# A change to a kernel

A Trainium2 kernel in raw Bass. Each change is traced through the code before it is run; then its result is given, and at the end why.

## The inputs

From the reference program:

~~~python
D_MODEL = 1024
BATCH = 1
SEQ = 256
DEPTH = 2
GRID_W = 64
CTX_LEN = 256
N_MOD = 6
NORM_EPS = 1e-6
NEG_INF = -1e30
ROPE_BASE = 10000.0
Q_BLOCK = 128
A_HEAD_DIM = 64
A_HEADS = D_MODEL // (2 * A_HEAD_DIM)
A_WIDTH = A_HEADS * A_HEAD_DIM
WIN_ROWS_MAX = 8
WIN_COLS = 16
B_WIDTH = D_MODEL // 2
B_CONV = 31
C_WIDTH = D_MODEL // 2
C_CONV = 3
D_QK_DIM = 64
D_V_DIM = 2 * D_QK_DIM
D_HEADS = D_MODEL // (4 * D_QK_DIM)
D_QK_COLS = D_HEADS * 2 * D_QK_DIM
D_WIDTH = D_HEADS * D_V_DIM
EVEN_IN = 3 * A_WIDTH + 2 * B_WIDTH
EVEN_OUT = A_WIDTH + B_WIDTH
ODD_IN = 3 * C_WIDTH + 2 * D_QK_COLS + D_WIDTH
ODD_OUT = C_WIDTH + D_WIDTH
N_GROUPS = 4
EXPERTS_PER_GROUP = 8
N_EXPERTS = N_GROUPS * EXPERTS_PER_GROUP
TOP_K = 2
D_EXPERT = D_MODEL // 4
N_EVEN = (DEPTH + 1) // 2
N_ODD = DEPTH // 2
kernel_name = "hybrid_natten_conformer_shortconv_diffattn_hmoe_dit"
_drawn_inputs = setup_inputs
def setup_inputs(seed: int = 0) -> dict:
    key = jax.random.key(seed)
    ks = iter(jax.random.split(key, 32))
    def nrm(shape, scale):
        return jax.random.normal(next(ks), shape, jnp.float32) * scale
    return {
        "x": nrm((BATCH, SEQ, D_MODEL), 1.0),
        "c": nrm((BATCH, D_MODEL), 1.0),
        "ctx": nrm((BATCH, CTX_LEN, D_MODEL), 1.0),
        "c_ctx": nrm((D_MODEL,), 1.0),
        "w_mod": nrm((DEPTH, D_MODEL, N_MOD * D_MODEL), D_MODEL ** -0.5),
        "b_mod": nrm((DEPTH, N_MOD * D_MODEL), 0.02),
        "norm_mix": 1.0 + nrm((DEPTH, D_MODEL), 0.05),
        "norm_ffn": 1.0 + nrm((DEPTH, D_MODEL), 0.05),
        "norm_final": 1.0 + nrm((D_MODEL,), 0.05),
        "even_w_in": nrm((N_EVEN, D_MODEL, EVEN_IN), D_MODEL ** -0.5),
        "even_w_out": nrm((N_EVEN, EVEN_OUT, D_MODEL), EVEN_OUT ** -0.5),
        "even_rpb": nrm((N_EVEN, A_HEADS, 2 * WIN_ROWS_MAX - 1, 2 * WIN_COLS - 1), 0.02),
        "even_dw": nrm((N_EVEN, B_CONV, B_WIDTH), B_CONV ** -0.5),
        "even_dw_b": nrm((N_EVEN, B_WIDTH), 0.01),
        "even_ln_g": 1.0 + nrm((N_EVEN, B_WIDTH), 0.05),
        "even_ln_b": nrm((N_EVEN, B_WIDTH), 0.01),
        "odd_w_in": nrm((N_ODD, D_MODEL, ODD_IN), D_MODEL ** -0.5),
        "odd_w_out": nrm((N_ODD, ODD_OUT, D_MODEL), ODD_OUT ** -0.5),
        "odd_conv": nrm((N_ODD, C_CONV, C_WIDTH), C_CONV ** -0.5),
        "odd_lambda": nrm((N_ODD, 4, D_QK_DIM), 0.1),
        "odd_subln": 1.0 + nrm((N_ODD, D_V_DIM), 0.05),
        "moe_wg": nrm((DEPTH, D_MODEL, N_GROUPS), D_MODEL ** -0.5),
        "moe_bg": nrm((DEPTH, N_GROUPS), 0.01),
        "moe_we": nrm((DEPTH, D_MODEL, N_EXPERTS), D_MODEL ** -0.5),
        "moe_be": nrm((DEPTH, N_EXPERTS), 0.01),
        "moe_w1": nrm((DEPTH, N_EXPERTS, D_MODEL, D_EXPERT), D_MODEL ** -0.5),
        "moe_w3": nrm((DEPTH, N_EXPERTS, D_MODEL, D_EXPERT), D_MODEL ** -0.5),
        "moe_w2": nrm((DEPTH, N_EXPERTS, D_EXPERT, D_MODEL), D_EXPERT ** -0.5),
    }
def setup_inputs(seed=0):
    import zlib
    import numpy as np
    out = dict(_drawn_inputs(seed))
    spreads = {}
    factors = {'even_rpb': 3.094, 'odd_subln': 2.754}
    for name, (base, spread) in spreads.items():
        noise = np.random.default_rng([zlib.crc32(name.encode()), seed]).standard_normal(out[name].shape)
        drawn = base * np.exp(spread * noise) if base else spread * noise
        out[name] = jnp.asarray(drawn.astype(out[name].dtype))
    for name, factor in factors.items():
        out[name] = (out[name] * factor).astype(out[name].dtype)
    return out
~~~

## The kernel

This version passes the check below. Parts that the changes do not touch are left out, as marked.

~~~python
from contextlib import ExitStack
import numpy as np
import concourse.bass as bass
from concourse import mybir
F32 = mybir.dt.float32
I32 = mybir.dt.int32
F16 = mybir.dt.float16
ALU = mybir.AluOpType
ACT = mybir.ActivationFunctionType
AX = mybir.AxisListType
P = 128
D = 1024
SEQ = 256
CTX = 256
TOK = SEQ + CTX
# ... lines 16 to 19 left out
NEG = -1e30
# ... lines 21 to 23 left out
PAD = TAPS // 2
# ... lines 25 to 29 left out
BLK = 256
# ... lines 31 to 34 left out
NBLK = TOK // CAP
# ... lines 36 to 38 left out
C_ID, C_TRI, C_ONE, C_PLACE, C_IOTA, C_VAL, C_POW, C_OFF = 0, 128, 256, 384, 416, 480, 496, 528
# ... lines 40 to 42 left out
LATENT, CONTEXT = 0, 1
def constants():
# ... lines 45 to 62 left out
    inv = np.power(np.float32(10000.0), -np.arange(quarter, dtype=np.float32) / quarter).astype(np.float32)
    t = np.arange(SEQ)
    place = np.stack([t // GRID_W, t % GRID_W]).astype(np.float32)
    axis, half, f = (i % 64) // 32, (i % 32) // 16, i % 16
    ang = (place[axis] * inv[f][:, None]).astype(np.float32)
# ... lines 68 to 81 stand in the diff
CONV_HALVES = [(what, b, ft) for b in (0, 1) for what in ("cc", "cu", "cb") for ft in (0, 1)]
CONV_WITH = {-1: CONV_HALVES[0:2], 0: CONV_HALVES[2:4], 1: CONV_HALVES[4:6]}
CONV_WITH.update({n: CONV_HALVES[n + 4:n + 5] for n in range(2, 8)})
def psum_plan():
    jobs, placed = [], {}
# ... lines 87 to 92 stand in the diff
    def transposed(k, *tiles):
        for t in tiles:
            for a in (0, 1):
                add(("hT", k, t, a), "act" if a else "dve")
    def mixed(l, t):
# ... lines 98 to 120 left out
    for v in (1, 0):
        add(("mod", 0, v), "dve")
        add(("col", 0, v), "dve")
        add(("u", 0, 1 - v), "act")
    add(("g", 0, 0), "act")
    add(("shift rows",), "dve")
    add(("g", 0, 1), "act")
    add(("shift",), "dve")
# ... lines 129 to 153 stand in the diff
    add(("var",), "act")
    for t in (3, 2):
        mixed(0, t)
    add(("mod", 1, 2), "dve")
    mixed(0, 1)
# ... lines 159 to 167 left out
    def conv_halves(k):
        for what, b, ft in CONV_WITH[k]:
            add((what, b, ft), "act" if what == "cc" else "dve")
    stream(LATENT)
    for what, s in (("dq", CONTEXT), ("dk", None)):
        for b in (0, 1):
            for ft in (0, 1):
                add((what, b, ft), "act")
# ... lines 176 to 180 left out
    for v in SUMMED[1:]:
        add(("mod", 1, v), "dve")
# ... lines 183 to 186 left out
    add(("col", 1, 4), "dve")
    add(("col", 1, 3), "dve")
# ... lines 189 to 198 left out
        add(("DT", g), "act")
    mixed(1, 1)
    norm_and_logits(1, ())
    add(("rank", 1), "dve")
    add(("slots", 1, 0), "dve")
# ... lines 204 to 221 stand in the diff
    even = []
    for i in range(len(EVEN_BLOCKS)):
        even.append((("in0", i), 1))
        if i in MOD_BEHIND:
            even.append((("mod",) + MOD_BEHIND[i], 4))
    odd = []
    for i in range(len(ODD_BLOCKS)):
        odd.append((("in1", i), 1))
        if i in SUMMED_AFTER:
            odd.append((("mod1", SUMMED_AFTER[i]), 4))
    for name, slots in (("mod01", 4), even[0], ("mod00", 4), *even[1:], ("mod", 4 * len(MOD_ORDER)), (("mod1", 2), 4),
                        ("out0", 4), ("moe0", MOE_SLOTS[0]), *odd, ("out1", 4), ("moe1", MOE_SLOTS[1])):
        at[name] = n
        n += slots
    return at
def summed_slots(at):
    return {at["mod1", v] + k for v in SUMMED for k in range(4)}
# ... lines 239 to 245 left out
LATE_BANKS = {(1, 0): 0, (1, 1): 1, (0, 0): 2, (0, 1): 4}
# ... lines 247 to 260 left out
def trunk(nc, A):
    plan = psum_plan()
    at = slots_before()
    by_vector = summed_slots(at)
    ctx = ExitStack()
    with ctx:
# ... lines 267 to 270 left out
        X = sb("X", [P, 4, D])
        ring = sb("ring", [P, RING, SLOT])
        RH = sb("RH", [P, 4096])
        RT = sb("RT", [P, 4096])
        RAB = sb("RAB", [P, 4096])
        G = sb("G", [P, 2, D])
# ... lines 277 to 284 left out
        RM = sb("RM", [P, 2288])
        BIASF = sb("BIAS", [P, SLOT])
        PR = sb("PR", [P, 2, 512])
        chan = sb("chan", [P, 4, 40])
        cols = sb("cols", [P, 4, 2, 2, 4, 2])
        small = sb("small", [P, 216])
# ... lines 291 to 293 left out
        ps = ctx.enter_context(nc.psum_tensor("ps", [P, BANKS, 512], F32))
        ident = const[:, C_ID:C_ID + P]
# ... lines 296 to 298 left out
        QK = RH[:, :].rearrange("p (f t) -> p f t", f=8)
# ... lines 300 to 306 left out
        PTC = RM[:, 0:1024].rearrange("p (h k q) -> p h k q", h=2, k=2)
        PROBS = [PR[:, :, :], G[:, 0, :].rearrange("p (h k) -> p h k", h=2), G[:, 1, :].rearrange("p (h k) -> p h k", h=2)]
# ... lines 309 to 313 left out
        Y = RAB[:, 2048:4096].rearrange("p (c t) -> p c t", c=4)
        DP = RAB[:, 2048:4096].rearrange("p (n k) -> p n k", n=4)
        Z = RM[:, :].rearrange("p (c s t) -> p c s t", c=4, s=2)
# ... lines 317 to 352 left out
        nmax = small[:, 64:96]
# ... lines 354 to 357 left out
        sums = small[:, 100:108]
# ... lines 359 to 394 left out
        psum_full = sem("psum_full")
        mod_summed = sem("mod_summed")
        act_drained = sem("act_drained")
# ... lines 398 to 473 left out
            last = NORM_ORDER[k][-1]
            drained(eng, "hT", k, last, 0)
            drained(eng, "hT", k, last, 1)
        first_bank, turned_bank = [(plan["slots", 1, 1]["bank"] + k) % BANKS for k in (1, 2)]
        block = ctx.enter_context(nc.Block())
# ... lines 479 to 484 stand in the diff
        def drained(eng, *name):
            job = plan[name]
            eng.wait_ge(act_drained if job["who"] == "act" else dve_drained, job["drained"])
        def spare_filled(l, n):
            return 32 * sum(n in SPARE[m].values() for m in range(l + 1))
# ... lines 490 to 504 left out
        def bias_row(eng, v):
            bias = A["b_mod"][1].rearrange("(v j n) -> v j n", j=4, n=BLK)
            for s in (LATENT, CONTEXT):
                eng.dma_start(modrow[s:P:32, v, :], bias[v]).then_inc(ld_bias1[v], 16)
# ... lines 509 to 535 left out
        def chained(eng, semaphore):
            count = [0]
            def step(ins, wait=True):
                count[0] += 1
                ins.then_inc(semaphore, 1)
                if wait:
                    eng.wait_ge(semaphore, count[0])
# ... lines 543 to 546 left out
        def _(sp):
# ... lines 548 to 580 left out
            def experts(l):
# ... lines 582 to 608 left out
                if l == 0:
# ... lines 610 to 612 left out
                    drained(sp, "OC", 3)
# ... lines 614 to 616 left out
                    drained(sp, "col", 1, 0)
# ... lines 618 to 678 left out
            sp.dma_start(X[:, 0:2, :], A["x"][0].rearrange("(t p) d -> p t d", p=P)).then_inc(ld_x, 16)
            sp.dma_start(X[:, 2:4, :], A["ctx"][0].rearrange("(t p) d -> p t d", p=P)).then_inc(ld_ctx, 16)
            modulation(0, (1,))
            for i, (_, _, b) in enumerate(EVEN_BLOCKS):
# ... lines 683 to 685 left out
                if i == 5:
                    drained(sp, "col", 0, 0)
# ... lines 688 to 697 left out
            drained(sp, "mod", 0, 2)
# ... lines 699 to 711 left out
            drained(sp, "mod", 0, 5)
# ... lines 713 to 729 left out
        def _(pe):
            order = iter(plan)
            used = [0]
            def open_bank(*name):
                assert next(order) == name, name
                for before in plan[name]["before"]:
                    drained(pe, *before)
                return bank_of(name)
# ... lines 738 to 775 left out
            def columns_of(l, v):
# ... lines 777 to 779 left out
                else:
                    drained(pe, "mod", l, v)
# ... lines 782 to 928 left out
            def experts(l):
                n0, base = EXPERTS * l, at[f"moe{l}"]
                def emptied(bank):
                    names = list(plan)[:plan["slots", l, 1]["n"] + 1]
                    drained(pe, *[n for n in names if plan[n]["bank"] <= bank < plan[n]["bank"] + plan[n]["wide"]][-1])
# ... lines 934 to 1014 left out
                def step(i, q, count):
                    T(*job_after(i, q, 1))
                    Hd(i, q - 1)
                    U(i, q)
                    if isinstance(i, int) and (i, q) == (LAST_GROUP, 1):
                        pe.wait_ge(late_ready, l + 1)
                    more(i, q, count)
                    used(i, q, (0, 1))
                    Dn(i, q - 1)
                    used(i, q - 1, (2,))
# ... lines 1025 to 1060 left out
                def late_results():
                    banks = {(t, h): open_bank("late", l, t, h) for t, h in LATE_BANKS}
# ... lines 1063 to 1105 left out
            modulation(0, 1, at["mod01"])
# ... lines 1107 to 1109 left out
            first_w = slot(at["in0", 0])
            def first_block(bank, ft, chunks, scaled=False):
                for c in chunks:
# ... lines 1113 to 1115 left out
                    mm = pe.matmul(bank, first_w[:, c, P * ft:P * (ft + 1)], hT[:, c, :],
# ... lines 1117 to 1119 left out
            close(first_block(open_bank("u", 0, 0), 0, range(NCH), scaled=True))
            bank = bank_of(("u", 0, 1))
# ... lines 1122 to 1124 left out
            modulation(0, 0, at["mod00"], give=0)
            first_block(bank, 1, range(4, NCH - 1))
            columns_of(0, 0)
            open_bank("u", 0, 1)
            close(first_block(bank, 1, (NCH - 1,)))
            w = slot(at["in0", 1])
            bank = open_bank("g", 0, 0)
            close(by_feature(bank, w, 0, hT, modulated=1))
            bank = open_bank("shift rows")
# ... lines 1134 to 1140 left out
            bank = open_bank("g", 0, 1)
            close(by_feature(bank, w, 1, hT))
            free(1)
            bank = open_bank("shift")
            drained(pe, "shift rows")
            for ft in (0, 1):
                mm = pe.matmul(bank[:, 8 * ft:8 * ft + 8].rearrange("p (j s) -> p j s", j=4), shift_rows[:, P * ft:P * (ft + 1)],
                               ident.rearrange("p (j k) -> p j k", j=4)[:, :, 0:2], start=True, stop=True)
                freed(mm)
            close(mm)
            bank = open_bank("chan")
            pe.wait_ge(ld_rows, 16 * 5)
            for c in range(4):
                mm = pe.transpose(bank[:, 40 * c:40 * c + 37], chan_rows[0:37, P * c:P * (c + 1)], ident[0:37, 0:37])
                freed(mm)
# ... lines 1156 to 1173 stand in the diff
                    for tp in (0, 1):
                        bank = open_bank(what, b, tp)
                        close(by_token(bank, w, (2 * tp, 2 * tp + 1), lambda c, t: hT[:, c, P * t:P * (t + 1)]))
                else:
                    for ft in (0, 1):
                        bank = open_bank(what, b, ft)
                        close(by_feature(bank, w, ft, hT))
                free(1)
# ... lines 1182 to 1192 stand in the diff
                bank = open_bank(what, hp)
                for n in ((4 * hp, 4 * hp + 1) if what == "OL" else (4 * hp + 2, 4 * hp + 3)):
                    drained(pe, "PT", n)
                if hp == 0:
                    for tp in (0, 1):
                        drained(pe, "v", 1, tp)
                probs = PTX if what == "OL" else PTC
                tiles = range(0 if what == "OL" else 2, 4)
                for i, kt in enumerate(tiles):
                    for hh in (0, 1):
                        p, h = slice(A_DIM * hh, A_DIM * (hh + 1)), 2 * hp + hh
# ... lines 1204 to 1209 stand in the diff
                if n % 4 == 2:
                    weighted("OL", n // 4)
                if n % 4 == 0 and n:
                    weighted("OC", n // 4 - 1)
                if n + S_AHEAD < UNITS:
                    scores(n + S_AHEAD)
                if n in MOD_AFTER:
                    modulation(*MOD_AFTER[n], at["mod"] + 4 * next(mods))
                if n in COL_AFTER:
                    columns_of(*COL_AFTER[n])
            weighted("OC", 3)
            bank = open_bank("mean")
            pe.wait_ge(conv_step, 4 * TAPS)
            for ct in range(4):
                mm = pe.matmul(bank, ones, Y[:, ct, :], start=(ct == 0), stop=(ct == 3))
            close(mm)
            columns_of(1, 1)
            columns_of(1, 0)
            drained(pe, "OC", 3)
            w = {b: slot(at["out0"] + b) for b in (0, 1)}
            banks = {(3, 0): bank_of(("out", 0, 3, 0))}
            for name in plan["out", 0, 3, 0]["before"]:
                drained(pe, *name)
            out_of(banks[3, 0], aT, range(4), w, 3, 0)
            bank = open_bank("var")
# ... lines 1235 to 1238 left out
            banks = {(3, 0): banks[3, 0], **{(t, h): open_bank("out", 0, t, h) for t in (3, 2) for h in (0, 1)}}
            for t, h in list(banks)[1:]:
                for b in (2 * h, 2 * h + 1):
                    w[b] = slot(at["out0"] + b)
                out_of(banks[t, h], aT, range(4), w, t, h)
            pe.wait_ge(b_ready, 4)
            for t, h in banks:
                close(out_of(banks[t, h], Y, range(4, NCH), w, t, h))
            def mixed_half(t, h):
                bank = open_bank("out", 0, t, h)
# ... lines 1249 to 1264 left out
            def stream_T(s):
                banks = [open_bank("xT", s, i) for i in range(4)]
                for t in (2 * s + 1, 2 * s):
                    pe.wait_ge(x_normed, h_before[2] + NORM_ORDER[2].index(t) + 1)
                    for i in range(4):
                        for r in (0, 1):
                            c, at_t = 2 * i + r, SEQ * r + P * (t % 2)
                            mm = pe.transpose(banks[i][:, at_t:at_t + P], H[:, t, P * c:P * (c + 1)], ident)
# ... lines 1273 to 1275 left out
            def diff_scores(n):
                h, qt = n // 2, n % 2
                if qt == 0:
                    pe.wait_ge(rot_ready, 4 + h + 1)
                for m in (0, 1):
                    bank = open_bank("DS", n, m)
                    mm = pe.matmul(bank, DQ[64 * m:64 * m + 64, h, P * qt:P * (qt + 1)],
                                   DK[64 * m:64 * m + 64, h, :], start=True, stop=True)
                    close(mm)
            def diff_probs_T(n):
                bank = open_bank("DPT", n)
                pe.wait_ge(probs_ready, UNITS + n + 1)
                for kt in range(4):
                    mm = pe.transpose(bank[:, P * kt:P * (kt + 1)], DP[:, 2 * (n % 2), P * kt:P * (kt + 1)], ident)
                close(mm)
            def diff_weighted(n):
                bank = open_bank("DO", n)
# ... lines 1293 to 1295 left out
                for kt in range(4):
# ... lines 1297 to 1345 left out
            banks = {(t, h): bank_of(("out", 1, t, h)) for t in (1, 0) for h in (0, 1)}
            for b in (0, 1):
                for ft in (0, 1):
                    drained(pe, "cb", b, ft)
# ... lines 1350 to 1378 left out
        def _(act):
            step = chained(act, act_step)
            def drain(out, bank, func=ACT.Copy, **kw):
                act.activation(out, bank, func, **kw).then_inc(act_drained, 1)
# ... lines 1383 to 1398 left out
            def first_norm_tile(t):
                act.wait_ge(ld_x if t < 2 else ld_ctx, 16)
                step(act.activation(H[:, t, :], X[:, t, :], ACT.Square, accum_out=sumsq[:, 0, t:t + 1]))
                act.activation(root[:, 0, t:t + 1], sumsq[:, 0, t:t + 1], ACT.Sqrt,
                               scale=1.0 / D, bias=eps).then_inc(norm_root, 1)
            def squares_of(l, t, h, after=False):
# ... lines 1405 to 1413 left out
                else:
                    act.activation(root[:, k, t:t + 1], part[:, 1:2], ACT.Sqrt,
                                   scale=1.0 / D, bias=part[:, 2:3]).then_inc(norm_root, 1)
# ... lines 1417 to 1425 left out
            def stream_T(s):
                for i in (1, 3):
                    bank = full(act, "xT", s, i)
                    for r in (0, 1):
                        ins = act.activation(hT[:, 2 * i + r, SEQ * s:SEQ * (s + 1)], bank[:, SEQ * r:SEQ * (r + 1)], ACT.Identity,
                                             scale=cols[:, 2, 1, r, i, s:s + 1], bias=cols[:, 2, 0, r, i, s:s + 1])
                    ins.then_inc(act_drained, 1)
            def rows_reversed(x):
                return x.rearrange("p (r t) -> p r t", t=GRID_W)[:, :, ::-1]
            def transposed(k):
                for t in NORM_ORDER[k]:
                    bank = full(act, "hT", k, t, 1)
                    drain(hT[:, 4:8, P * t:P * (t + 1)], bank.rearrange("p (j t) -> p j t", j=4))
            def modulated(l, t):
                k, s = 1 + 2 * l, t // 2
                bank = full(act, "hT", k, t, 1)
                drained(act, "col", l, 3)
                drained(act, "col", l, 4)
                for j in range(4):
                    c = 4 + j
                    ins = act.activation(hT[:, c, P * t:P * (t + 1)], bank[:, P * j:P * (j + 1)], ACT.Identity,
                                         scale=cols[:, k, 1, c % 2, c // 2, s:s + 1], bias=cols[:, k, 0, c % 2, c // 2, s:s + 1])
                ins.then_inc(act_drained, 1)
            def feature_logits(l, t):
                bank = full(act, "lgT", l, t)
                drain(LT[:, t, :], bank[:, 0:P])
            def tile_rows(l, t):
                for a in (0, 1):
                    drain(H[:, t, 512 * a:512 * (a + 1)], full(act, "h2", l, t, a))
# ... lines 1455 to 1470 left out
            def router_exps(l):
                act.wait_ge(router_max, l + 1)
                act.activation(rexp[:, :, :], rarg[:, :, :], ACT.Exp).then_inc(router_exp, 1)
# ... lines 1474 to 1555 left out
            drained(act, "col", 0, 1)
            hT_drained(act, 0)
            for c in range(NCH):
                act.activation(hT[:, c, SEQ:TOK], hT[:, c, SEQ:TOK], ACT.Identity,
# ... lines 1560 to 1565 left out
            drained(act, "col", 0, 0)
            act.wait_ge(hT_context, NCH)
            for c in range(NCH):
                if c == NCH - 1:
                    full(act, "u", 0, 1)
                act.activation(hT[:, c, SEQ:TOK], hT[:, c, SEQ:TOK], ACT.Identity,
                               bias=cols[:, 0, 0, c % 2, c // 2, CONTEXT:CONTEXT + 1]).then_inc(hT_context, 1)
            act.wait_ge(z_clear, 1)
            drained(act, "shift")
            for f in (0, 1):
                bank = full(act, "u", 0, f)
                for s in (LATENT, CONTEXT):
                    ins = act.activation(Z[:, f, s, PAD:PAD + SEQ], bank[:, SEQ * s:SEQ * (s + 1)], ACT.Identity,
                                         bias=first_shift[:, 2 * f + s:2 * f + s + 1])
# ... lines 1580 to 1595 stand in the diff
                        bank = full(act, what, b, f)
                        drain(Z[:, 2 * b + f, :, PAD:PAD + SEQ], bank.rearrange("p (s t) -> p s t", s=2))
                    elif what == "g":
                        ct = 2 * b + f
                        bank = full(act, what, b, f)
                        if ct >= 2:
                            act.wait_ge(gated_in, ct - 1)
                        drain(SG[:, ct % 2, :], bank, ACT.Sigmoid)
                    elif what == "q":
                        bank = full(act, what, b, f)
                        act.activation(rows_reversed(QK[:, 2 * b + f, 0:SEQ]), bank[:, 0:SEQ].rearrange("p (r t) -> p r t", t=GRID_W),
                                       ACT.Copy, scale=A_DIM ** -0.5)
                        drain(QK[:, 2 * b + f, SEQ:TOK], bank[:, SEQ:TOK], scale=A_DIM ** -0.5)
                    elif what == "k":
                        drain(QK[:, 4 + 2 * b + f, :], full(act, what, b, f))
                    else:
                        bank = full(act, what, b, f)
                        drain(V[:, 2 * f:2 * f + 2, BLK * b:BLK * (b + 1)], bank.rearrange("p (t n) -> p t n", t=2))
            def head_outputs(what, hp):
                bank = full(act, what, hp)[:, 0:SEQ]
                if what == "OL":
                    drain(rows_reversed(aT[:, hp, 0:SEQ]), bank.rearrange("p (r t) -> p r t", t=GRID_W))
# ... lines 1618 to 1626 stand in the diff
                    full(act, "OC", hp - 1)
# ... lines 1628 to 1634 stand in the diff
                    head_outputs("OC", hp - 1)
                if n + S_AHEAD < UNITS:
                    exps(n + S_AHEAD)
            load_gate(act, 0, 2)
            head_outputs("OC", 3)
            for ct in range(4):
                act.wait_ge(centred, ct + 1)
                act.activation(SQ[:, ct, :], Y[:, ct, :], ACT.Square).then_inc(squared, 1)
            drain(SD, full(act, "var"), ACT.Sqrt, scale=1.0 / 512, bias=eps)
            for ct in range(4):
                act.wait_ge(ln_scaled, ct + 1)
                act.activation(Y[:, ct, :], Y[:, ct, :], ACT.Silu, scale=chan[:, ct, 32:33],
                               bias=chan[:, ct, 33:34]).then_inc(b_ready, 1)
# ... lines 1648 to 1651 left out
            drained(act, "mod", 1, 2)
# ... lines 1653 to 1660 left out
            act.activation(lam[:, 2:4], lam[:, 0:2], ACT.Exp).then_inc(lam_exp, 1)
# ... lines 1662 to 1667 left out
            def diff_exps(n):
                act.wait_ge(max_ready, UNITS + n + 1)
                for m in (0, 1):
                    drain(DP[:, 2 * (n % 2) + m, :], ps[:, plan["DS", n, m]["bank"], :], ACT.Exp,
                          bias=nmax[:, 2 * n + m:2 * n + m + 1], accum_out=sums[:, 2 * (n % 4) + m:2 * (n % 4) + m + 1])
            def conv_halves(n):
                for what, b, ft in CONV_WITH[n]:
                    if what == "cc":
                        drain(CC[:, 2 * b + ft, :], full(act, what, b, ft)[:, 0:SEQ])
            for b in (0, 1):
                for f in (0, 1):
                    drain(DQ[:, 2 * b + f, :], full(act, "dq", b, f)[:, 0:SEQ], scale=64 ** -0.5)
            stream_T(CONTEXT)
            for b in (0, 1):
                for f in (0, 1):
                    drain(DK[:, 2 * b + f, :], full(act, "dk", b, f))
            for b in (0, 1):
                for f in (0, 1):
                    bank = full(act, "dv", b, f)
                    drain(V[:, 2 * f:2 * f + 2, BLK * b:BLK * (b + 1)], bank.rearrange("p (t n) -> p t n", t=2))
# ... lines 1688 to 1690 left out
            for n in range(2 * D_HEADS):
# ... lines 1692 to 1694 left out
                drain(DPT[n % 2], bank.rearrange("p (c t) -> p c t", c=2))
# ... lines 1696 to 1698 left out
                if n == 3:
                    router_weights(act, 1)
                    drained(act, "mod", 1, 5)
# ... lines 1702 to 1704 left out
            act.activation(droot, dss, ACT.Sqrt, scale=1.0 / P, bias=eps).then_inc(o_root, 1)
            for g in (0, 1):
                drain(dT[:, 2 * g:2 * g + 2, :], full(act, "DT", g).rearrange("p (h q) -> p h q", h=2), ACT.Identity, scale=sublns)
# ... lines 1708 to 1714 left out
            for i, t in enumerate(TILE_ORDER[2]):
# ... lines 1716 to 1720 left out
        def _(dve):
            step = chained(dve, dve_step)
            def done(ins):
                ins.then_inc(dve_drained, 1)
# ... lines 1725 to 1729 left out
            def modulation(l, v):
# ... lines 1731 to 1736 left out
                if v in (1, 4):
                    drained(dve, "mod", l, v)
                    dve.scalar_tensor_tensor(out=modrow[:, v, :], in0=modrow[:, v, :], scalar=1.0,
                                             in1=grow[:, v // 4, :], op0=ALU.add, op1=ALU.mult).then_inc(row_scale, 1)
            def summed(v):
                first, sums_of = at["mod1", v], row_sums[v]
                count = NCH * SUMMED.index(v)
                for c in range(NCH):
# ... lines 1745 to 1748 left out
                    if c == 0:
                        ins = dve.tensor_scalar(sums_of, w, weight_of_row, None, ALU.mult)
                    else:
                        dve.wait_ge(mod_summed, count + c)
                        ins = dve.scalar_tensor_tensor(out=sums_of, in0=w, scalar=weight_of_row, in1=sums_of,
                                                       op0=ALU.mult, op1=ALU.add)
                    ins.then_inc(mod_summed, 1)
            def normed_tile(k, t):
                dve.wait_ge(norm_root, h_before[k] + NORM_ORDER[k].index(t) + 1)
                step(dve.reciprocal(rstd[:, k, t:t + 1], root[:, k, t:t + 1]))
                dve.tensor_scalar(H[:, t, :], X[:, t, :], rstd[:, k, t:t + 1], None, ALU.mult).then_inc(x_normed, 1)
# ... lines 1760 to 1771 left out
            def modulated(l, t):
                k, s = 1 + 2 * l, t // 2
                bank = full(dve, "hT", k, t, 0)
                drained(dve, "col", l, 3)
                drained(dve, "col", l, 4)
                for c in range(4):
                    ins = dve.tensor_scalar(hT[:, c, P * t:P * (t + 1)], bank[:, P * c:P * (c + 1)],
# ... lines 1779 to 1781 left out
            def gated_half(l, t, h):
# ... lines 1783 to 1791 left out
                dve.tensor_tensor(X[:, t, half], X[:, t, half], PR[:, i % 2, :], ALU.add).then_inc(x_updated, 1)
# ... lines 1793 to 1941 left out
            def experts(l):
# ... lines 1943 to 1972 left out
                def late_slots():
                    dve.wait_ge(routed, l + 1)
                    for t in (0, 1):
# ... lines 1976 to 1979 left out
                        ins = dve.tensor_scalar(first_weight[:, t, :], ident, topw[:, t, 0:1], None, ALU.mult)
                    ins.then_inc(late_hot_ready, 1)
# ... lines 1982 to 2016 left out
            def late_pair(l):
                for t in LATE_TILES:
# ... lines 2019 to 2025 left out
                    for h in (0, 1):
                        half = slice(512 * h, 512 * (h + 1))
                        bank = full(dve, "late", l, t, h)
                        if l == 1:
                            dve.tensor_tensor(X[:, t, half], X[:, t, half], bank, ALU.add).then_inc(x_updated, 1)
                            continue
# ... lines 2032 to 2038 left out
                        dve.tensor_tensor(X[:, t, half], X[:, t, half], b, ALU.add).then_inc(x_updated, 1)
            def context_pair():
                units = [(t, h) for t in TILE_ORDER[4][2:] for h in (0, 1)]
                for n, (t, h) in enumerate(units):
# ... lines 2043 to 2048 left out
                    dve.tensor_tensor(X[:, t, half], X[:, t, half], b, ALU.add).then_inc(x_updated, 1)
            def stream_T(s):
                for i in (0, 2):
                    bank = full(dve, "xT", s, i)
                    for r in (0, 1):
                        ins = dve.tensor_scalar(hT[:, 2 * i + r, SEQ * s:SEQ * (s + 1)], bank[:, SEQ * r:SEQ * (r + 1)],
                                                cols[:, 2, 1, r, i, s:s + 1], cols[:, 2, 0, r, i, s:s + 1], ALU.mult, ALU.add)
                    done(ins)
            def columns_of(l, v):
                done(dve.tensor_copy(cols[:, 2 * l + v // 3, v % 3, :, :, :].rearrange("p h j s -> p (h j s)"),
                                     full(dve, "col", l, v)[:, 0:16]))
# ... lines 2060 to 2065 left out
            drained(dve, "col", 0, 1)
# ... lines 2067 to 2071 left out
            drained(dve, "col", 0, 0)
# ... lines 2073 to 2082 left out
            done(dve.tensor_reduce(first_shift.rearrange("p (f s) -> p f s", f=2),
                                   full(dve, "shift")[:, 0:16].rearrange("p (f j s) -> p f s j", f=2, j=4), AX.X, ALU.add))
# ... lines 2085 to 2094 left out
            for pair in (0, 1):
                dve.wait_ge(gated_in, 2 * pair + 2)
                for k in range(TAPS):
                    for i in (0, 1):
                        if k:
                            dve.wait_ge(conv_step, 2 * (TAPS * pair + k - 1) + i + 1)
                        tap(2 * pair + i, k).then_inc(conv_step, 1)
# ... lines 2102 to 2108 stand in the diff
                    dve.wait_ge(bias_ready, 2 * ft + 2)
# ... lines 2110 to 2116 stand in the diff
                probs = PROBS[n % 3][:, :, 0 if n % 4 < 2 else SEQ:TOK]
                if n >= 1:
                    dve.wait_ge(probs_ready, n)
# ... lines 2120 to 2128 stand in the diff
                if n + S_AHEAD < UNITS:
                    maxima(n + S_AHEAD)
                if n in MOD_AFTER:
                    modulation(*MOD_AFTER[n])
                if n in COL_AFTER:
                    columns_of(*COL_AFTER[n])
            bank = full(dve, "mean")
            for ct in range(4):
                ins = dve.scalar_tensor_tensor(out=Y[:, ct, :], in0=bank, scalar=-1.0 / 512, in1=Y[:, ct, :],
                                               op0=ALU.mult, op1=ALU.add)
                ins.then_inc(centred, 1)
# ... lines 2140 to 2179 left out
            for col in (0, SEQ + 1):
                step(dve.memset(CU[:, :, col:col + 1], 0.0))
            dve.wait_ge(ld_rot, 16)
            stream_T(CONTEXT)
            def diff_maxima(n):
                banks = [full(dve, "DS", n, m) for m in (0, 1)]
                for m in (0, 1):
                    step(dve.tensor_reduce((m1, m2)[m], banks[m], AX.X, ALU.max), wait=False)
                step.sync()
                dve.tensor_scalar(nmax[:, 2 * n:2 * n + 2], small[:, 96:98], -1.0, None, ALU.mult).then_inc(max_ready, 1)
# ... lines 2190 to 2213 left out
            def conv_halves(n):
                for what, b, ft in CONV_WITH[n]:
                    ct = 2 * b + ft
                    if what == "cu":
                        drained(dve, "cc", b, ft)
                        done(dve.tensor_tensor(CU[:, ct, 1:1 + SEQ], full(dve, "cu", b, ft)[:, 0:SEQ], CC[:, ct, :], ALU.mult))
                        drained(dve, "cu", b, ft)
# ... lines 2221 to 2269 left out
        def _(pool):
# ... lines 2271 to 2275 left out
            def mask(h):
                pool.wait_ge(ld_bias[h % 4], 32 * (h // 4 + 1))
                for half in (0, 1):
# ... lines 2279 to 2282 left out
                    ins = pool.affine_select(out=hi, in_=hi, compare_op=ALU.is_ge, fill=NEG, base=54,
# ... lines 2284 to 2286 left out
                    else:
                        ins.then_inc(bias_ready, 1)
# ... lines 2289 to 2291 left out
            def experts(l):
# ... lines 2293 to 2299 left out
                def gather(i, q):
# ... lines 2301 to 2303 left out
                    col = idx[:, 0, 0, e:e + 1] if isinstance(e, int) else idx[:, 0, 0, bass.ds(e, 1)]
                    pool.tensor_copy(GIDX[q % 4], col).then_inc(gidx_ready, 1)
# ... lines 2306 to 2310 left out
                def scatter(i, q):
# ... lines 2312 to 2314 left out
                    col = idx[:, 0, 1, e:e + 1] if isinstance(e, int) else idx[:, 0, 1, bass.ds(e, 1)]
                    pool.tensor_copy(SIDX[b], col).then_inc(sidx_ready, 1)
# ... lines 2317 to 2438 left out
~~~

## The check

Each version is built for the chip and then run in the instruction-level simulator with its race detector on. The run must end, and the outputs must be finite and agree with the reference within bounds. A version can fail by a data race, a semaphore race, a deadlock, NaN or inf, wrong values, a read of memory that it has not written, or a refusal by the build. The simulator fills memory that was never written with NaN and refuses most reads of bytes that still belong to an earlier tile.

## Change 1, to the kernel above

~~~diff
--- before.py
+++ after.py
@@ -68,14 +68,18 @@
     rot = np.concatenate([np.cos(ang), np.sin(ang) * np.where(half == 0, -1.0, 1.0)[:, None]], 1)
     return c, rot.astype(np.float32)
 TILE_ORDER = {4: (1, 0, 3, 2), 2: (1, 0)}
-S_AHEAD = 2
+S_AHEAD = 3
+S_EARLY = 2
 UNITS = 2 * A_HEADS
 MOD_BEHIND = {5: (0, 2), 8: (0, 3)}
 MOD_ORDER = [(0, 4), (0, 5), (1, 0), (1, 1)]
 SUMMED = [2, 4, 3, 5]
 SUMMED_AFTER = {2: 4, 3: 3, 5: 5}
-MOD_AFTER = {2 * m + 1: lv for m, lv in enumerate(MOD_ORDER)}
+MOD_AFTER = {4 * m + 1: lv for m, lv in enumerate(MOD_ORDER)}
 COL_AFTER = {2: (0, 3), 4: (0, 4)}
+S_BANK = (0, 2, 4, 5)
+PT_BANK = (6, 6, 6, 6)
+V_BANK = {(0, 0): 5, (0, 1): 4, (1, 0): 7, (1, 1): 5}
 EVEN_BLOCKS = [("u", 0, 6), ("g", 0, 8), ("u", 1, 7), ("g", 1, 9), ("q", 0, 0), ("q", 1, 1),
                ("k", 0, 2), ("k", 1, 3), ("v", 0, 4), ("v", 1, 5)]
 NORM_ORDER = [(1, 0, 3, 2), (3, 2, 1, 0), (1, 0, 3, 2), (1, 0), (1, 0)]
@@ -87,6 +91,8 @@
     def add(name, who, wide=1, bank=None):
         jobs.append((name, who, wide))
         placed[name] = bank
+    def scores(n):
+        add(("S", n), "act", 2 if n % 4 < 2 else 1, bank=S_BANK[n % 4])
     def late(l):
         for (t, h), bank in LATE_BANKS.items():
             add(("late", l, t, h), "dve", bank=bank)
@@ -129,25 +135,28 @@
     add(("chan",), "dve")
     for i, (what, b, _) in list(enumerate(EVEN_BLOCKS))[2:]:
         if (what, b) == ("v", 0):
-            for n in range(S_AHEAD):
-                add(("S", n), "act", 2)
+            for n in range(S_EARLY):
+                scores(n)
         for f in (0, 1):
-            add((what, b, f), "act")
+            add((what, b, f), "act", bank=V_BANK[b, f] if what == "v" else None)
         if i in MOD_BEHIND:
-            add(("mod",) + MOD_BEHIND[i], "dve")
+            add(("mod",) + MOD_BEHIND[i], "dve", bank=6 if what == "v" else None)
+    for n in range(S_EARLY, S_AHEAD):
+        scores(n)
     for n in range(UNITS):
-        add(("PT", n), "act", 2)
+        add(("PT", n), "act", 2 if n % 4 < 2 else 1, bank=PT_BANK[n % 4])
         if n % 4 == 2:
-            add(("OL", n // 4), "act")
+            add(("OL", n // 4), "act", bank=7)
         if n % 4 == 0 and n:
-            add(("OC", n // 4 - 1), "act")
+            add(("OC", n // 4 - 1), "act", bank=0)
         if n + S_AHEAD < UNITS:
-            add(("S", n + S_AHEAD), "act", 2)
+            scores(n + S_AHEAD)
         if n in MOD_AFTER:
-            add(("mod",) + MOD_AFTER[n], "dve")
+            add(("mod",) + MOD_AFTER[n], "dve", bank=3)
         if n in COL_AFTER:
-            add(("col",) + COL_AFTER[n], "dve")
-    add(("OC", 3), "act")
+            add(("col",) + COL_AFTER[n], "dve", bank={2: 4, 0: 1}[n % 4])
+    add(("OC", 3), "act", bank=0)
+    jobs.append(("next bank", 1, None))
     add(("mean",), "dve")
     add(("col", 1, 1), "dve")
     add(("col", 1, 0), "dve")
@@ -204,18 +213,23 @@
     add(("slots", 1, 1), "dve")
     late(1)
     plan, drained, last_of_bank, at = {}, {"act": 0, "dve": 0}, {}, 0
-    for n, (name, who, wide) in enumerate(jobs):
+    n = 0
+    for name, who, wide in jobs:
+        if name == "next bank":
+            at = who
+            continue
         if placed[name] is None:
             at += at % wide
             banks = [(at + k) % BANKS for k in range(wide)]
             at += wide
         else:
-            banks = [placed[name]]
+            banks = [placed[name] + k for k in range(wide)]
         drained[who] += 1
         plan[name] = dict(n=n, bank=banks[0], wide=wide, full=n + 1, who=who, drained=drained[who],
                           before=[last_of_bank[b] for b in banks if b in last_of_bank])
         for b in banks:
             last_of_bank[b] = name
+        n += 1
     return plan
 def slots_before():
     at, n = {}, 0
@@ -479,6 +493,9 @@
         def bank_of(name):
             bank, wide = plan[name]["bank"], plan[name]["wide"]
             return ps[:, bank, :] if wide == 1 else ps[:, bank:bank + wide, :]
+        def unit_bank(kind, n):
+            bank = bank_of((kind, n))
+            return bank if n % 4 < 2 else bank.rearrange("p (h k) -> p h k", h=2)
         def full(eng, *name):
             eng.wait_ge(psum_full, plan[name]["full"])
             return bank_of(name)
@@ -1156,18 +1173,19 @@
             close(mm)
             def scores(n):
                 ft, qt = n // 4, n % 4
-                bank = open_bank("S", n)
+                open_bank("S", n)
+                bank = unit_bank("S", n)
                 drained(pe, "q", ft // 2, ft % 2)
                 drained(pe, "k", ft // 2, ft % 2)
                 k0 = 0 if qt < 2 else SEQ
                 for hh in (0, 1):
                     p = slice(A_DIM * hh, A_DIM * (hh + 1))
-                    mm = pe.matmul(bank[:, hh, k0:TOK], QK[p, ft, P * qt:P * (qt + 1)], QK[p, 4 + ft, k0:TOK],
+                    mm = pe.matmul(bank[:, hh, :], QK[p, ft, P * qt:P * (qt + 1)], QK[p, 4 + ft, k0:TOK],
                                    start=True, stop=True)
                 close(mm)
             for i, (what, b, _) in list(enumerate(EVEN_BLOCKS))[2:]:
                 if (what, b) == ("v", 0):
-                    for n in range(S_AHEAD):
+                    for n in range(S_EARLY):
                         scores(n)
                 w = slot(at["in0", i])
                 if what == "v":
@@ -1182,11 +1200,13 @@
                 if i in MOD_BEHIND:
                     modulation(*MOD_BEHIND[i], at[("mod",) + MOD_BEHIND[i]])
             def probs_T(n):
-                bank = open_bank("PT", n)
+                open_bank("PT", n)
+                bank = unit_bank("PT", n)
                 pe.wait_ge(probs_ready, n + 1)
+                k0 = 0 if n % 4 < 2 else 2
                 for hh in (0, 1):
-                    for kt in range(0 if n % 4 < 2 else 2, 4):
-                        mm = pe.transpose(bank[:, hh, P * kt:P * (kt + 1)], PROBS[n % 3][:, hh, P * kt:P * (kt + 1)], ident)
+                    for kt in range(k0, 4):
+                        mm = pe.transpose(bank[:, hh, P * (kt - k0):P * (kt - k0 + 1)], PROBS[n % 3][:, hh, P * kt:P * (kt + 1)], ident)
                         freed(mm)
                 close(mm)
             def weighted(what, hp):
@@ -1204,6 +1224,8 @@
                         mm = pe.matmul(bank[p, 0:SEQ], V[:, kt, A_DIM * h:A_DIM * (h + 1)], probs[:, hh, i, :],
                                        start=(i == 0), stop=(kt == 3))
                 close(mm)
+            for n in range(S_EARLY, S_AHEAD):
+                scores(n)
             mods = iter(range(len(MOD_AFTER)))
             for n in range(UNITS):
                 probs_T(n)
@@ -1580,16 +1602,16 @@
                 ins.then_inc(act_drained, 1)
             def exps(n):
                 act.wait_ge(max_ready, n + 1)
-                bank = bank_of(("S", n))
+                bank = unit_bank("S", n)
                 keys = slice(0 if n % 4 < 2 else SEQ, TOK)
                 for hh in (0, 1):
-                    ins = act.activation(PROBS[n % 3][:, hh, keys], bank[:, hh, keys], ACT.Exp, bias=nmax[:, 2 * n + hh:2 * n + hh + 1],
+                    ins = act.activation(PROBS[n % 3][:, hh, keys], bank[:, hh, :], ACT.Exp, bias=nmax[:, 2 * n + hh:2 * n + hh + 1],
                                          accum_out=sums[:, 2 * (n % 4) + hh:2 * (n % 4) + hh + 1])
                 ins.then_inc(act_drained, 1)
             for what, b, _ in EVEN_BLOCKS[1:]:
                 if (what, b) == ("v", 0):
                     act.wait_ge(gated_in, 4)
-                    for n in range(S_AHEAD):
+                    for n in range(S_EARLY):
                         exps(n)
                 for f in (0, 1):
                     if what == "u":
@@ -1618,9 +1640,12 @@
                 else:
                     drain(aT[:, hp, SEQ:TOK], bank)
             act.wait_ge(conv_step, 4 * TAPS)
+            for n in range(S_EARLY, S_AHEAD):
+                exps(n)
             for n in range(UNITS):
                 hp, qt = n // 4, n % 4
-                bank = full(act, "PT", n)
+                full(act, "PT", n)
+                bank = unit_bank("PT", n)
                 if qt == 0 and hp:
                     full(act, "OL", hp - 1)
                 if qt == 2 and hp:
@@ -1628,7 +1653,7 @@
                 if qt < 2:
                     drain(PTX[:, :, :, P * qt:P * (qt + 1)], bank.rearrange("p h (k q) -> p h k q", k=4))
                 else:
-                    drain(PTC[:, :, :, P * (qt - 2):P * (qt - 1)], bank[:, :, SEQ:TOK].rearrange("p h (k q) -> p h k q", k=2))
+                    drain(PTC[:, :, :, P * (qt - 2):P * (qt - 1)], bank.rearrange("p h (k q) -> p h k q", k=2))
                 if qt == 2:
                     head_outputs("OL", hp)
                 if qt == 0 and hp:
@@ -2102,7 +2127,8 @@
                 modulation(*list(MOD_BEHIND.values())[pair])
             def maxima(n):
                 ft, qt = n // 4, n % 4
-                bank = full(dve, "S", n)
+                full(dve, "S", n)
+                bank = unit_bank("S", n)
                 if n >= 1:
                     dve.wait_ge(max_ready, n)
                 if qt < 2:
@@ -2110,7 +2136,7 @@
                     start, slot = (2 - 2 * qt) * GRID_W, 2 * (ft % 2)
                     bias = BIAS[:, slot:slot + 2, :, :].rearrange("p h j k -> p h (j k)")[:, :, start:start + SEQ]
                     step(dve.tensor_tensor(bank[:, :, 0:SEQ], bank[:, :, 0:SEQ], bias, ALU.add))
-                step(dve.tensor_reduce(small[:, 96:98], bank[:, :, 0 if qt < 2 else SEQ:TOK], AX.X, ALU.max))
+                step(dve.tensor_reduce(small[:, 96:98], bank, AX.X, ALU.max))
                 dve.tensor_scalar(nmax[:, 2 * n:2 * n + 2], small[:, 96:98], -1.0, None, ALU.mult).then_inc(max_ready, 1)
             def normalise(n):
                 drained(dve, "S", n)
@@ -2120,9 +2146,11 @@
                 step(dve.reciprocal(rsum[:, 0:2], sums[:, 2 * (n % 4):2 * (n % 4) + 2]))
                 step(dve.tensor_scalar(probs[:, 0, :], probs[:, 0, :], rsum[:, 0:1], None, ALU.mult), wait=False)
                 dve.tensor_scalar(probs[:, 1, :], probs[:, 1, :], rsum[:, 1:2], None, ALU.mult).then_inc(probs_ready, 1)
-            for n in range(S_AHEAD):
+            for n in range(S_EARLY):
                 maxima(n)
             normalise(0)
+            for n in range(S_EARLY, S_AHEAD):
+                maxima(n)
             for n in range(UNITS):
                 if n + 1 < UNITS:
                     normalise(n + 1)
~~~

### Trace

1. Hunks in order.
- Constants: `S_AHEAD` 2→3, new `S_EARLY = 2`; `MOD_AFTER` keys become 1, 5, 9, 13; `S_BANK = (0, 2, 4, 5)`, `PT_BANK` all 6, `V_BANK`.
- `psum_plan.scores`: S job is 2 banks wide for n%4<2, 1 bank otherwise, at a fixed bank.
- Plan body: v, mod, PT, OL (7), OC (0), col placed by hand; S2 added before the unit loop; cursor reset to bank 1.
- Plan assembly: placed jobs take `wide` banks; `n` skips the marker.
- `unit_bank`: a 1-bank job is viewed as [P, 2, 256].
- PE `scores`, `probs_T`: write through `unit_bank`; `scores(2)` before the loop.
- ACT `exps`, PT drains; `exps(2)` after `wait_ge(conv_step, 4 * TAPS)`.
- DVE `maxima`; `maxima(2)` after `normalise(0)`.

2. Shapes. A_HEADS = 8, UNITS = 16, TOK = 512, SEQ = 256. Wide unit: `bank[:, hh, :]` is 512 columns, against `QK[p, 4 + ft, 0:512]`. Narrow unit: 256 columns, against `QK[p, 4 + ft, 256:512]`. `exps` maps 256 columns to `keys` 256:512. `probs_T` narrow: kt 2, 3 land at 0:128 and 128:256 of each half, drained as k=2 into PTC. The reduce in `maxima` covers exactly the written columns. All agree.

3. Plan bookkeeping. The marker is appended to `jobs` directly and skipped before `placed[name]` and `drained[who]` are touched. `n` counts real jobs only, so `full = n + 1` still equals the number of closes. `{2: 4, 0: 1}[n % 4]` is evaluated at n=2 (bank 4) and n=4 (bank 1); both keys exist. Banks: S0 0-1, S1 2-3, S2 4, S3 5, PT wide 6-7, PT narrow 6; none exceeds 7.

4. PE order against the plan (`assert next(order) == name`). Plan: S0, S1, v00, v01, mod(0,3), v10, v11, S2, then PT n, OL, OC, S n+3, mod, col. PE issues `scores(0..1)` at ("v", 0), the v banks, `modulation` at i=8, `scores(2)`, then the loop in that order. ACT drains: exps 0, 1, v's, `exps(2)`, then PT n, OL, OC, `exps(n + 3)`. DVE: mods and cols at the same n. The counts match.

5. Does the deeper look-ahead deadlock? Start: v00 bank 5, v01 bank 4, mod(0,3) bank 6, v10 bank 7, v11 bank 5 after v00, S2 bank 4 after v01, PT0 banks 6-7 after mod(0,3) and v10. DVE drains mod(0,3) before `maxima(0)`; PE reaches it without needing exps 0 or 1, since no v bank is 0-3. ACT's `exps(0)` then gets `max_ready` 1. `maxima(2)` needs S2, which needs v01 drained, which follows `exps(1)`, which needs only `maxima(1)`. No cycle at the start.

6. Loop trips. n=1: PT1 (6-7) after PT0; S4 (0-1) after S0; mod on bank 3 after S1. n=2: PT2 (6), OL0 (7) after PT1, S5 (2-3) after S1 and mod (DVE iteration 1), col(0,3) on 4 after S2. n=3: S6 (4) after col(0,3), drained in DVE iteration 2. n=4: PT4 after PT3 and OL0; OC0 (0) after S4, exp'd in ACT iteration 1; col(0,4) on 1 after S4. n=5: S8 (0-1) after OC0 and col(0,4); mod on 3 after S5. n=12: OC2 after S12, S15. Each `before` is drained in an earlier or the same trip without needing later PE work. `bias_ready` for ft=1 is now awaited in DVE iteration 1; the DMA lines and part of the Pool lines that feed it are left out.

7. PROBS has three slots, `n % 3`. `exps(n + 3)` overwrites the slot that `probs_T(n)` reads. On ACT it follows `full(act, "PT", n)` in the same iteration, and that close sits on the last transpose of PT n. The Trainium skill, TensorE: Matmul & The Clock Gate, states that matmuls end in program order, so all transposes have finished. DVE's in-place scaling of slot n precedes `probs_ready` n+1, which PE awaited. The WAR is closed. `exps(2)` writes `G[:, 1, :]` after the `conv_step` wait, where it already stood in effect at iteration 0.

8. `sums` slot `n % 4`: `exps(n + 3)` writes the slot of unit n−1, whose reciprocal was stepped before `probs_ready` n, itself before PT n−1 closed. `nmax` has 32 columns for 16 units. `small[:, 96:98]` reuse is held by `dve.wait_ge(max_ready, n)`. PTX/PTC overwrites remain behind `full(act, "OL"/"OC", hp - 1)`. These hold.

9. Two PSUM readers of one S bank: `exps(n)` waits `max_ready` n+1, after the reduce; PE reuse waits on ACT's drain. Ordered.

10. The narrow score unit. Before the change every S job was `add(("S", n), "act", 2)`: head hh=0 wrote bank b and hh=1 wrote bank b+1. Now for n=2, ft=0, qt=2, bank 4:
- hh=0: `p = slice(0, 64)`, output bank 4 columns 0:256, operands `QK[0:64, 0, 256:384]` and `QK[0:64, 4, 256:512]`.
- hh=1: `p = slice(64, 128)`, output bank 4 columns 256:512, operands on partitions 64:128.
A_DIM's definition is left out; the pair of slices over 128 partitions and A_HEAD_DIM give 64. Both outputs cover all 128 partitions, so all four quadrants of bank 4.

11. Are these two matmuls in different row tiles? The contraction is 64 partitions, starting at 0 and at 64. The TensorE page states that the row position follows the operands' start partition, and that matmuls in distinct row groups run concurrently. So they are row tiles 0 and 64. The passing code's separate banks per head, and the two separate `("DS", n, m)` banks in `diff_scores`, fit this reading.

12. Is anything ordering them? The loop body is only `mm = pe.matmul(..., start=True, stop=True)`; `close(mm)` comes after the loop and attaches to the second. No wait lies between. Program-order completion does not prevent overlap in time. The Trainium skill, PSUM — Partial Sum Buffer, states that different row tiles may not access one bank at once, that software must synchronise them, and that two such writes of one tiling mode into one bank × quadrant raise the collision error. This is an unordered PSUM bank conflict, at S2 and again at S3, S6, S7, S10, S11, S14, S15.

13. Remaining places. The second `start=True` clears written-bits but not data, and nothing accumulates there, so values are not lost that way. Narrow `probs_T` transposes read all 128 partitions with the full `ident`: one row tile, no conflict. `weighted` writes `bank[p, 0:SEQ]` from 128-partition operands: column tiles in different quadrants, allowed. After the loop, "mean" takes bank 1 after S12, drained long before.

14. Weighing. Counts, shapes, plan order and SBUF reuse close, and no deadlock appears in the printed lines. The one fault found is step 12: two row-tile matmuls writing bank 4 with no wait, present on every schedule, first met at `scores(2)`. The forecast is a failure as a PSUM bank conflict there.

Verdict before the run: it fails with a data race (chance of passing: 22 in 100).

### Result

The version failed with a data race.

~~~text
PsumBankConflict: PSUM bank conflict (core 0): PE WRITE(ps) and the earlier PE WRITE(ps) both use PSUM bank 4, partitions 0-31, and nothing orders them: the earlier instruction is PE instruction #379 and engine PE is only synchronized with PE instructions through #346. PSUM collision: two Tensor Engine matmuls from different row tiles (stationary operands at SBUF partitions 0 and 64, tiling mode 64x128) write the same PSUM bank quadrant (partitions 0-127 and 0-127) without ordering. The PE array runs different row tiles of one tiling mode concurrently; on trn2 this is NRT error 1004 (PSUM_COLLISION) at 4 or more fp32 columns per matmul and silently wrong sums at 1-2 columns.
Prior Instruction I-1412 :  PE Matmult wait:S[act_drained]>=17 out=[dt.float32@ps_set+2048:[[4096, 128], [1, 256]]] in=[dt.float32@RH_set+2304:[[4096, 64], [1, 256]], dt.float32@RH_set+256:[[4096, 64], [1, 128]]] start_tensor_calc=True stop_tensor_calc=True tile_size=(64, 128) tile_position=(0, 0) 
Current Instruction I-1413 :  PE Matmult out=[dt.float32@ps_set+2304:[[4096, 128], [1, 256]]] in=[dt.float32@RH_set+264448:[[4096, 64], [1, 256]], dt.float32@RH_set+262400:[[4096, 64], [1, 128]]] start_tensor_calc=True stop_tensor_calc=True tile_size=(64, 128) tile_position=(64, 0)  update:S[psum_full]++1
~~~

## Trying a fix

Step 12 found this fault. PE writes I-1412 (tile position 0) and I-1413 (64) are the heads of `scores(2)` at bank 4, offsets 2048 and 2304. Every narrow unit needs a completion wait between its heads; separate banks would undo the packing. No second place shows it.

~~~diff
--- before.py
+++ after.py
@@ -409,4 +409,5 @@
         psum_full = sem("psum_full")
         mod_summed = sem("mod_summed")
+        score_half = sem("score_half")
         act_drained = sem("act_drained")
         dve_drained = sem("dve_drained")
@@ -1181,6 +1182,10 @@
                 for hh in (0, 1):
                     p = slice(A_DIM * hh, A_DIM * (hh + 1))
+                    if qt >= 2 and hh == 1:
+                        pe.wait_ge(score_half, 2 * ft + qt - 1)
                     mm = pe.matmul(bank[:, hh, :], QK[p, ft, P * qt:P * (qt + 1)], QK[p, 4 + ft, k0:TOK],
                                    start=True, stop=True)
+                    if qt >= 2 and hh == 0:
+                        mm.then_inc(score_half, 1)
                 close(mm)
             for i, (what, b, _) in list(enumerate(EVEN_BLOCKS))[2:]:
~~~

The increment sits on the first head's matmul itself, so the wait orders the second row tile after its completion. Units 2, 3, 6, 7 up to 15 count 1 to 8, and each increment follows the previous wait, so the counts do not race. One more semaphore is needed. The larger risk is a fault that the conflict hid: likely a left-out bias or weight load whose gate assumed the old look-ahead or the old modulation trips. Chance of passing: 82 in 100.

The patched version passed the check.

The pass confirms that one wait per narrow unit closes the conflict, and that the fixed banks and the deeper look-ahead hold behind it; the patched version was not run on a chip. The patch cures the fault: the second head starts only after the first has completed. It gives up the overlap of the two heads in units with `qt >= 2`, and one semaphore. The forecast's bias and weight loads were a guess at left-out lines; no fault showed there. The printed code shows no other place to mend.

## Why change 1 failed

The rule is in the Trainium skill, PSUM — Partial Sum Buffer: two TensorE writes from different row tiles of one tiling mode may not use one bank × quadrant at once, and software must order them. The same unwaited loop stood in the earlier kernel, where each head had a bank of its own.

A chip would show the fault too: the skill page reports error 1004 at 4 or more fp32 columns, and these matmuls write 256.

The trace in hindsight. The forecast before the first run was right, and steps 10 to 12 decided it. The result confirms the 64 that step 10 inferred for the left-out `A_DIM`.

Steps 3, 5, 6 and 7 rested in part on left-out lines (`close`, the `bias_ready` feed, the DVE modulation waits). The failing run did not test the bank reuse that step 6 traces through the loop. The patched version keeps those banks and that order, and its pass bears step 6 out. The trace named no second fault, and none showed.

To carry over. When a change packs two matmul outputs into the same quadrant of one PSUM bank, check the start partitions of their operands: contractions on partitions 0:64 and 64:128 are different row tiles and, in one tiling mode, need separate banks or quadrants, or an ordering such as a wait on the first one's completion.
